# A change to a kernel

A Trainium2 kernel in Tile. Each change is traced through the code before it is run; then its result is given, and at the end why.

## The inputs

From the reference program:

~~~python
D_MODEL = 1024
BATCH = 1
SEQ = 512
DEPTH = 1
HQ_A = 8
HKV_A = 2
DH_A = 64
WINDOW = 128
BLOCK_A = 128
H_B = 4
DK_B = 128
DV_B = 256
GK_RANK = 16
GATE_NORMALIZER = 16.0
CHUNK_B = 64
SUB_B = 16
D_FF = 2816
CONV_W = 3
EPS = 1e-6
QA_W = HQ_A * DH_A
KVA_W = HKV_A * DH_A
QKB_W = H_B * DK_B
VB_W = H_B * DV_B
SPLITS = (QA_W, KVA_W, KVA_W, QKB_W, QKB_W, VB_W, VB_W, GK_RANK, D_MODEL, D_MODEL)
IN_W = QA_W + 2 * KVA_W + 2 * QKB_W + 2 * VB_W + GK_RANK + 2 * D_MODEL
kernel_name = "hybrid_swa_sink_gla_convffn"
_drawn_inputs = setup_inputs
def setup_inputs(seed: int = 0) -> dict:
    key = jax.random.key(seed)
    ks = jax.random.split(key, 17)
    nrm = lambda k, shape, scale: jax.random.normal(k, shape, jnp.float32) * scale
    return {
        "x": nrm(ks[0], (BATCH, SEQ, D_MODEL), 1.0),
        "ln_mix_g": 1.0 + nrm(ks[1], (DEPTH, D_MODEL), 0.05),
        "w_in": nrm(ks[2], (DEPTH, D_MODEL, IN_W), D_MODEL ** -0.5),
        "q_norm_g": 1.0 + nrm(ks[3], (DEPTH, DH_A), 0.05),
        "k_norm_g": 1.0 + nrm(ks[4], (DEPTH, DH_A), 0.05),
        "sinks": nrm(ks[5], (DEPTH, HQ_A), 1.0),
        "w_gk_up": nrm(ks[6], (DEPTH, GK_RANK, QKB_W), GK_RANK ** -0.5),
        "b_gk": nrm(ks[7], (DEPTH, QKB_W), 0.1),
        "gla_norm_g": 1.0 + nrm(ks[8], (DEPTH, DV_B), 0.05),
        "w_branch_a": nrm(ks[9], (DEPTH, QA_W, D_MODEL), QA_W ** -0.5),
        "w_branch_b": nrm(ks[10], (DEPTH, VB_W, D_MODEL), VB_W ** -0.5),
        "w_out": nrm(ks[11], (DEPTH, D_MODEL, D_MODEL), D_MODEL ** -0.5),
        "ln_ffn_g": 1.0 + nrm(ks[12], (DEPTH, D_MODEL), 0.05),
        "w_ffn_in": nrm(ks[13], (DEPTH, D_MODEL, 2 * D_FF), D_MODEL ** -0.5),
        "conv_w": nrm(ks[14], (DEPTH, CONV_W, D_FF), CONV_W ** -0.5),
        "conv_b": nrm(ks[15], (DEPTH, D_FF), 0.02),
        "w_ffn_out": nrm(ks[16], (DEPTH, D_FF, D_MODEL), D_FF ** -0.5),
    }
def setup_inputs(seed=0):
    import zlib
    import numpy as np
    out = dict(_drawn_inputs(seed))
    spreads = {}
    factors = {'q_norm_g': 8.0,
     'k_norm_g': 8.0,
     'sinks': 63.576,
     'b_gk': 3.686,
     'gla_norm_g': 3.405,
     'conv_b': 5.548}
    for name, (base, spread) in spreads.items():
        noise = np.random.default_rng([zlib.crc32(name.encode()), seed]).standard_normal(out[name].shape)
        drawn = base * np.exp(spread * noise) if base else spread * noise
        out[name] = jnp.asarray(drawn.astype(out[name].dtype))
    for name, factor in factors.items():
        out[name] = (out[name] * factor).astype(out[name].dtype)
    return out
~~~

## The kernel

This version passes the check below.

~~~python
from contextlib import ExitStack, contextmanager
import concourse.bass as bass
import concourse.tile as tile
from concourse import mybir
from concourse.masks import make_identity
from concourse._compat import with_exitstack
F32 = mybir.dt.float32
F32R = mybir.dt.float32r
U32 = mybir.dt.uint32
AF = mybir.ActivationFunctionType
ALU = mybir.AluOpType
AX = mybir.AxisListType.X
P = 128
S = 512
D = 1024
NB = S // P
KT = D // P
HQ, HKV, DH = 8, 2, 64
HB, DK, DV = 4, 128, 256
RANK = 16
FF = 2816
NF = FF // P
EPS = 1e-6
O_QA, O_KA, O_QB, O_KB, O_VB, O_RB, O_GK, O_GA, O_GB = 0, 512, 768, 1280, 1792, 2816, 3840, 3856, 4880
STAGES = (32, 8, 2, 1)
NEG = -1.0e30
WARM = 8
@with_exitstack
def hybrid_trunk(ctx: ExitStack, tc: tile.TileContext, x, ln_mix_g, w_in, q_norm_g, k_norm_g, sinks, w_gk_up,
                 b_gk, gla_norm_g, w_branch_a, w_branch_b, w_out, ln_ffn_g, w_ffn_in, conv_w, conv_b, w_ffn_out,
                 out):
    nc = tc.nc
    x, out = x[0], out[0]
    w_in, w_a, w_b, w_o, w_fi, w_fo = (w[0] for w in (w_in, w_branch_a, w_branch_b, w_out, w_ffn_in, w_ffn_out))
    const = ctx.enter_context(tc.tile_pool(name="const", bufs=1))
    wpool = ctx.enter_context(tc.tile_pool(name="wpool", bufs=1))
    apool = ctx.enter_context(tc.tile_pool(name="apool", bufs=1))
    tpool = ctx.enter_context(tc.tile_pool(name="tpool", bufs=1))
    psum = ctx.enter_context(tc.tile_pool(name="psum", bufs=1, space=bass.MemoryType.PSUM))
    uid = [0]
    def nm(s):
        uid[0] += 1
        return f"{s}_{uid[0]}"
    def ctile(shape, name, dt=F32):
        return const.tile(shape, dt, tag=name, name=name)
    def slot(name, dt=F32):
        return apool.tile([P, 2048], dt, tag="slot", name=nm(name), bufs=10)
    def tmp(shape, name, dt=F32):
        n = 1
        for d in shape[1:]:
            n *= d
        tag, size, bufs = ("t0", 16, 12) if n <= 16 else ("t2", 514, 8) if n <= 514 else ("t4", 1040, 3)
        t = tpool.tile([P, size], dt, tag=tag, name=nm(name), bufs=bufs)[0:shape[0], 0:n]
        if len(shape) == 4:
            return t.rearrange("p (a b c) -> p a b c", a=shape[1], b=shape[2])
        return v3(t, shape[1]) if len(shape) == 3 else t
    def bank(name="ps"):
        return psum.tile([P, 512], F32, tag="ps", name=nm(name), bufs=8)
    def v3(ap, a):
        return ap.rearrange("p (a b) -> p a b", a=a)
    def order(ins):
        return tc.keep_in_program_order(ins)
    def matmul(ps, lhsT, rhs, start, stop):
        order(nc.tensor.matmul(ps, lhsT, rhs, start=start, stop=stop))
    def transpose(ps, src, idn):
        order(nc.tensor.transpose(ps, src, idn))
    @contextmanager
    def in_order():
        traced = nc.cur_bb.bb.instructions
        first = len(traced)
        yield
        prev = {}
        for ins in traced[first:]:
            if ins.engine in prev:
                tc.add_manual_dep(ins, prev[ins.engine], mybir.DependencyInfo(
                    mybir.DependencyClass.NoSync, mybir.DependencyReason.DATA), reason="in_order")
            prev[ins.engine] = ins.name
    clock, streams, done, last = [0.0], [], set(), {}
    def step(s):
        try:
            s[0] = clock[0] + next(s[1])
        except StopIteration:
            streams.remove(s)
    def tick(us):
        clock[0] += us
        for s in list(streams):
            if s[0] <= clock[0]:
                step(s)
    def spawn(gen):
        streams.append([clock[0], gen])
        return streams[-1]
    def drain(s):
        while s in streams:
            step(s)
    xs = [slot("x01"), slot("x23")]
    xt = [v3(xs[b // 2], 2)[:, b % 2, :] for b in range(NB)]
    nc.sync.dma_start(xt[0], x[0:P, :])
    mix_rows, mix_row = tmp([KT, P], "mix_rows"), tmp([1, D], "mix_row")
    nc.sync.dma_start(mix_rows, ln_mix_g[0].rearrange("(k p) -> k p", p=P))
    nc.sync.dma_start(mix_row, ln_mix_g)
    ident = ctile([P, P], "ident")
    make_identity(nc, ident)
    neghalf = ctile([P, 16], "neghalf")
    nc.vector.memset(neghalf, -0.5)
    ones = tmp([1, P], "ones")
    nc.vector.memset(ones, 1.0)
    nc.scalar.activation(tmp([P, 16], "table"), neghalf, AF.Square)
    ps = bank("warm")
    for _ in range(WARM):
        matmul(ps[:, 0:P], ident, ident, True, True)
    mix_g = ctile([P, KT], "mix_g")
    r_col, r_row = ctile([P, NB], "r_col"), ctile([P, S], "r_row")
    ps = bank()
    transpose(ps[:, 0:KT], mix_rows[0:KT, 0:P], ident[0:KT, 0:KT])
    nc.vector.tensor_copy(mix_g, ps[:, 0:KT])
    R_CW, R_CB, R_BG, R_GN, R_Q, R_K, NR = 0, 66, 88, 92, 94, 95, 96
    prm = ctile([P, NR], "prm")
    sink = ctile([P, HQ], "sink")
    mask = {}
    def load_params():
        rows = tmp([P, P], "prm_rows")
        nc.sync.dma_start(rows[R_CW:R_CB, :], conv_w[0].rearrange("w (j p) -> (w j) p", p=P))
        nc.sync.dma_start(rows[R_CB:R_BG, :], conv_b[0].rearrange("(j p) -> j p", p=P))
        nc.sync.dma_start(rows[R_BG:R_GN, :], b_gk[0].rearrange("(j p) -> j p", p=P))
        nc.sync.dma_start(rows[R_GN:R_Q, :], gla_norm_g[0].rearrange("(j p) -> j p", p=P))
        for i in range(2):
            nc.sync.dma_start(rows[R_Q:R_K, i * DH:(i + 1) * DH], q_norm_g)
            nc.sync.dma_start(rows[R_K:NR, i * DH:(i + 1) * DH], k_norm_g)
        nc.sync.dma_start(sink, sinks.broadcast_to([P, HQ]))
        return rows
    def params(rows):
        ps = bank()
        transpose(ps[:, 0:NR], rows[0:NR, :], ident[0:NR, 0:NR])
        nc.vector.tensor_copy(prm, ps[:, 0:NR])
        nc.vector.tensor_scalar_mul(prm[:, R_Q:R_K], prm[:, R_Q:R_K], DH ** -0.5)
    def make_masks():
        low = ctile([P, P], "low")
        nc.gpsimd.memset(low, 1.0)
        nc.gpsimd.affine_select(out=low, in_=low, compare_op=ALU.is_ge, fill=0.0, base=0, pattern=[[-1, P]],
                                channel_multiplier=1)
        upp = ctile([P, P], "upp")
        nc.gpsimd.memset(upp, 1.0)
        nc.gpsimd.affine_select(out=upp, in_=upp, compare_op=ALU.is_ge, fill=0.0, base=0, pattern=[[1, P]],
                                channel_multiplier=-1)
        slow = ctile([P, P], "slow")
        nc.gpsimd.memset(slow, 1.0)
        nc.gpsimd.affine_select(out=slow, in_=slow, compare_op=ALU.is_ge, fill=0.0, base=-1, pattern=[[-1, P]],
                                channel_multiplier=1)
        for L in STAGES:
            per = 4 if L > 1 else 2
            ng = P // (per * L)
            m = ctile([P, per - 1, ng], f"smask{L}")
            nc.gpsimd.memset(m, 1.0)
            for j in range(per - 1):
                nc.gpsimd.affine_select(out=m[:, j, :], in_=m[:, j, :], compare_op=ALU.is_ge, fill=0.0, base=-j * L,
                                        pattern=[[-per * L, ng]], channel_multiplier=1)
                nc.gpsimd.affine_select(out=m[:, j, :], in_=m[:, j, :], compare_op=ALU.is_ge, fill=0.0,
                                        base=(j + 1) * L - 1, pattern=[[per * L, ng]], channel_multiplier=-1)
            mask[L] = m
        mask.update(low=low, upp=upp, slow=slow)
    units, chunks = [], []
    def unit(loads, shape):
        units.append((loads, shape, []))
        return len(units) - 1
    def chunk(u, sl, shape, mm):
        chunks.append((u, sl, shape, mm))
    loaded = {}
    def load(u):
        if u in loaded or u >= len(units):
            return
        loads, shape, _ = units[u]
        n = shape[0] * shape[1]
        t = wpool.tile([P, 2048], F32, tag="raw", name=nm("raw"), bufs=3)[:, :n]
        t = t.rearrange("p (a b) -> p a b", a=shape[0])
        for dst, src in loads:
            nc.sync.dma_start(t[:, :, dst[0]:dst[1]], src)
        loaded[u] = t
    split, o1 = {}, []
    def do_split(i):
        if i not in split and i < len(chunks):
            run(split_steps(i))
    def split_steps(i):
        u, sl, shape, _ = chunks[i]
        for uu in range(u, u + 3 if i > 1 else 2):
            load(uu)
        n = shape[0] * shape[1]
        src = loaded[u][:, sl[0], sl[1]]
        if i in o1:
            t = slot("wo1", F32R)
            h, l = t[:, 0:n], t[:, D:D + n]
        else:
            h = wpool.tile([P, 1088], F32R, tag="wh", name=nm("wh"), bufs=4)[:, :n]
            l = wpool.tile([P, 1088], F32R, tag="wl", name=nm("wl"), bufs=4)[:, :n]
        split[i] = h, l = [t.rearrange("p (a b) -> p a b", a=shape[0]) for t in (h, l)]
        half = shape[0] // 2 if i < 2 else shape[0]
        for k in range(0, shape[0], half):
            k = slice(k, k + half)
            nc.scalar.copy(h[:, k], src[:, k])
            nc.vector.tensor_sub(l[:, k], src[:, k], h[:, k].bitcast(F32))
            yield
    def mm3(ps, lh, ll, rh, rl, first, last):
        matmul(ps, lh, rh, first, False)
        matmul(ps, lh, rl, False, False)
        matmul(ps, ll, rh, False, last)
    def rstd(ss, n, scale, name, r=None):
        t = tmp([P, n], name + "_v")
        nc.vector.tensor_scalar(t, ss, scale, EPS, ALU.mult, ALU.add)
        r = tmp([P, n], name + "_r") if r is None else r
        nc.gpsimd.tensor_tensor(r, t, neghalf[:, 0:n], ALU.pow)
        return r
    def act_pair(tag):
        h = apool.tile([P, KT, S], F32R, tag=tag + "h", name=nm(tag + "h"), bufs=1)
        l = apool.tile([P, KT, S], F32R, tag=tag + "l", name=nm(tag + "l"), bufs=1)
        return h, l
    def norm(src, gain, out):
        ss = tmp([P, 1], "nss")
        nc.scalar.activation(out, src, AF.Square, accum_out=ss)
        r = rstd(ss, 1, 1.0 / D, "n")
        nc.vector.scalar_tensor_tensor(out, src, r, gain, ALU.mult, ALU.mult)
    def mix_steps(b):
        tok = slice(b * P, (b + 1) * P)
        H, L = (t[:, :, tok] for t in hT)
        pss = []
        for half in range(2):
            w = slice(half * 512, (half + 1) * 512)
            if b > 0:
                nc.vector.tensor_tensor(xg[b % 2][:, w], xt[b][:, w], mix_g_rows[half], ALU.mult)
                yield
            pss.append(bank())
            for i in range(4):
                c = slice((4 * half + i) * P, (4 * half + i + 1) * P)
                transpose(pss[half][:, i * P:(i + 1) * P], (xg[b % 2] if b else xt[b])[:, c], ident)
            yield
        for half in range(2):
            if b > 0:
                ks = slice(4 * half, 4 * half + 4)
                nc.scalar.copy(H[:, ks, :], v3(pss[half], 4))
                nc.vector.tensor_sub(L[:, ks, :], v3(pss[half], 4), H[:, ks, :].bitcast(F32))
            else:
                for i in range(4):
                    k = 4 * half + i
                    ps, g = pss[half][:, i * P:(i + 1) * P], mix_g[:, k:k + 1]
                    nc.scalar.mul(H[:, k, :], ps, g)
                    nc.vector.scalar_tensor_tensor(L[:, k, :], ps, g, H[:, k, :].bitcast(F32), ALU.mult, ALU.subtract)
            yield
    def mix_norm(b):
        ss = tmp([P, 1], "nss")
        nc.scalar.activation(tmp([P, D], "t4a"), xt[b], AF.Square, accum_out=ss)
        rstd(ss, 1, 1.0 / D, "n", r_col[:, b:b + 1])
    def transpose_steps(h, H, L, b):
        pss = [bank() for _ in range(2)]
        dst = [(slice(None), slice(4 * half, 4 * half + 4), slice(b * P, (b + 1) * P)) for half in range(2)]
        for half, ps in enumerate(pss):
            for i in range(4):
                k = 4 * half + i
                transpose(ps[:, i * P:(i + 1) * P], h[:, k * P:(k + 1) * P], ident)
        yield
        for d, ps in zip(dst, pss):
            nc.scalar.copy(H[d], v3(ps, 4))
            yield
        for d, ps in zip(dst, pss):
            nc.vector.tensor_sub(L[d], v3(ps, 4), H[d].bitcast(F32))
            yield
    def run(steps):
        for _ in steps:
            pass
    hT = act_pair("act")
    st = {}
    def tok_major(act, key, ncols, kts, first, last, evac):
        def mm(i):
            H, L = act()
            if first:
                st[key] = [bank() for _ in range(NB)]
            wh, wl = split[i]
            for j, k in enumerate(kts):
                for b in range(NB):
                    sl = (slice(None), k, slice(b * P, (b + 1) * P))
                    f, l_ = first and j == 0, last and j == len(kts) - 1
                    ps = st[key][b][:, 0:ncols]
                    mm3(ps, H[sl], L[sl], wh[:, j, :], wl[:, j, :], f, l_)
                    if l_:
                        evac(b, ps)
                    tick(3 * ncols / 2400)
            if last:
                done.add(key)
        return mm
    def col_major(act, kt, evac, ncol=1, toks=None):
        def mm(i):
            H, L = act()
            wh, wl = split[i]
            for c in range(ncol):
                ps = bank()
                for t0, t1 in toks or ((0, S),):
                    for k in range(kt):
                        w = slice(c * P, (c + 1) * P)
                        mm3(ps[:, t0:t1], wh[:, k, w], wl[:, k, w], H[:, k, t0:t1], L[:, k, t0:t1], k == 0,
                            k == kt - 1)
                        if k == kt - 1 and t1 == S:
                            evac(c, ps)
                        tick(3 * (t1 - t0) / 2400)
        return mm
    def win(c0, c1, k0=0, k1=KT, w=w_in):
        return w.rearrange("(k p) c -> p k c", p=P)[:, k0:k1, c0:c1]
    act_h = lambda: hT
    zk = slot("zk")[:, 0:NB * 272].rearrange("p (a b) -> p a b", a=NB)
    for u2 in range(2):
        u = unit([((0, 256), win(O_KA, O_QB, 4 * u2, 4 * u2 + 4)),
                  ((256, 272), win(O_GK, O_GA, 4 * u2, 4 * u2 + 4))], (4, 272))
        chunk(u, (slice(0, 4), slice(0, 272)), (4, 272), None)
    def kvg(b, half):
        ps = st["kvg", b] if half else bank()[:, 0:272]
        st["kvg", b] = ps
        wh, wl = split[half]
        for k in range(4):
            sl = (slice(None), 4 * half + k, slice(b * P, (b + 1) * P))
            mm3(ps, hT[0][sl], hT[1][sl], wh[:, k, :], wl[:, k, :], half + k == 0, half + k == 4)
        if half:
            nc.vector.tensor_scalar_mul(zk[:, b, :], ps, r_col[:, b:b + 1])
    def tok_group(act, key, w, c0, evac):
        for u2 in range(2):
            u = unit([((0, 512), win(c0, c0 + 512, 4 * u2, 4 * u2 + 4, w))], (4, 512))
            for c in range(2):
                k0 = 4 * u2 + 2 * c
                chunk(u, (slice(2 * c, 2 * c + 2), slice(0, 512)), (2, 512),
                      tok_major(act, key, 512, (k0, k0 + 1), k0 == 0, k0 == 6, evac))
    def col_group(act, w, c0, ntile, evac):
        for j in range(0, ntile, 2):
            u = unit([((0, 256), win(c0 + j * P, c0 + (j + 2) * P, 0, KT, w))], (KT, 256))
            for c in range(2):
                chunk(u, (slice(0, KT), slice(c * P, (c + 1) * P)), (KT, P),
                      col_major(act, KT, lambda _, ps, j=j + c: evac(j, ps)))
    zqs = []
    def zq(b):
        if not zqs:
            zqs.append(v3(slot("zq"), NB))
        return zqs[0][:, b, :]
    tok_group(act_h, "qa", w_in, O_QA, lambda b, ps: nc.scalar.mul(zq(b), ps, r_col[:, b:b + 1]))
    qk = []
    def qk_evac(which):
        def f(j, ps):
            if not qk:
                qk.extend(v3(slot("qk"), 2 * HB) for _ in range(2))
            for pair in range(2):
                o, t = qk[pair][:, HB * which + j, :], slice(256 * pair, 256 * pair + 256)
                if which == 0:
                    nc.vector.scalar_tensor_tensor(o, ps[:, t], DK ** -0.5, r_row[:, t], ALU.mult, ALU.mult)
                else:
                    nc.vector.tensor_tensor(o, ps[:, t], r_row[:, t], ALU.mult)
        return f
    col_group(act_h, w_in, O_QB, HB, qk_evac(0))
    col_group(act_h, w_in, O_KB, HB, qk_evac(1))
    vb_s = []
    def vb(b):
        if not vb_s:
            vb_s.extend((slot("vb01"), slot("vb23")))
        return v3(vb_s[b // 2], 2)[:, b % 2, :]
    for half in range(2):
        tok_group(act_h, f"vb{half}", w_in, O_VB + 512 * half,
                  lambda b, ps, half=half: nc.scalar.mul(vb(b)[:, half * 512:(half + 1) * 512], ps, r_col[:, b:b + 1]))
    gates = {}
    def gate(which, j):
        key = (which, j // 4)
        if key not in gates:
            gates[key] = v3(slot(f"gate{which}"), 4)
        return gates[key][:, j % 4, :]
    def gate_evac(which):
        def f(j, ps):
            nc.vector.tensor_tensor(gate(which, j), ps, r_row, ALU.mult)
        return f
    col_group(act_h, w_in, O_GA, KT, gate_evac("a"))
    yaT, ybT, mT, h2T = [], [], [], []
    n_a = len(chunks)
    for j in range(0, KT, 4):
        u = unit([((0, 512), win(j * P, (j + 4) * P, 0, 4, w_a))], (4, 512))
        for c in range(2):
            def evac_a(c2, ps, j=j + 2 * c):
                g = gate("a", j + c2)
                nc.vector.tensor_tensor(g, ps, g, ALU.mult)
            chunk(u, (slice(0, 4), slice(c * 256, (c + 1) * 256)), (4, 256), col_major(lambda: yaT, 4, evac_a, 2))
    col_group(act_h, w_in, O_GB, KT, gate_evac("b"))
    n_rb0 = len(chunks)
    def rb_evac(half):
        def f(b, ps):
            y = vb(b)[:, half * 512:(half + 1) * 512]
            s = tmp([P, 512], "t2a")
            r = r_col[:, b:b + 1]
            nc.scalar.activation(s, ps, AF.Sigmoid, scale=r)
            nc.vector.scalar_tensor_tensor(s, ps, r, s, ALU.mult, ALU.mult)
            nc.vector.tensor_tensor(y, y, s, ALU.mult)
        return f
    for half in range(2):
        tok_group(act_h, f"rb{half}", w_in, O_RB + 512 * half, rb_evac(half))
    n_rb = len(chunks)
    class Halves:
        def __init__(self, pair):
            self.pair = pair
        def __getitem__(self, sl):
            p, k, t = sl
            return self.pair[k // 4][p, k % 4, t]
    def evac_b(j, ps):
        if not mT:
            for n in ("mh", "ml"):
                mT.append([v3(slot(n, F32R), 4) for _ in range(2)])
        H, L = (m[j // 4][:, j % 4, :] for m in mT)
        g = gate("b", j)
        nc.vector.tensor_tensor(g, ps, g, ALU.mult)
        nc.vector.tensor_tensor(g, g, gate("a", j), ALU.add)
        nc.scalar.copy(H, g)
        nc.vector.tensor_sub(L, g, H.bitcast(F32))
    def branch_first(i):
        if i < n_rb + 3:
            return
        pss = [bank() for _ in range(4)]
        for half in range(2):
            if half:
                drain(busy["yb"])
            H, L = ybT[half]
            for c, ps in enumerate(pss):
                wh, wl = split[n_rb + c]
                for k in range(4):
                    kk = 4 * half + k
                    mm3(ps, wh[:, kk, :], wl[:, kk, :], H[:, k, :], L[:, k, :], kk == 0, kk == KT - 1)
                    tick(3 * S / 2400)
                if half:
                    evac_b(c, ps)
    act_y = lambda: (Halves([ybT[0][0], ybT[1][0]]), Halves([ybT[0][1], ybT[1][1]]))
    for j in range(0, KT, 2):
        u = unit([((0, 256), win(j * P, (j + 2) * P, 0, KT, w_b))], (KT, 256))
        for c in range(2):
            chunk(u, (slice(0, KT), slice(c * P, (c + 1) * P)), (KT, P), branch_first if j < 4 else
                  col_major(act_y, KT, lambda _, ps, j=j + c: evac_b(j, ps)))
    x1s = []
    def x1(b):
        return v3(x1s[b // 2], 2)[:, b % 2, :]
    act_m = lambda: (Halves(mT[0]), Halves(mT[1]))
    def out_evac(b, ps):
        y = x1(b)[:, 0:512]
        nc.vector.tensor_tensor(y, ps, y, ALU.add)
    tok_group(act_m, "o0", w_o, 0, out_evac)
    n_o0 = len(chunks)
    for u2 in range(2):
        u = unit([((0, 512), win(512, 1024, 4 * u2, 4 * u2 + 4, w_o))], (4, 512))
        for c in range(2):
            o1.append(len(chunks))
            def mm_o1(i, end=len(o1) == 4):
                if not end:
                    return
                H, L = act_m()
                for b in range(NB):
                    ps = bank()
                    for k in range(KT):
                        wh, wl = (t[:, k % 2, :] for t in split[o1[k // 2]])
                        sl = (slice(None), k, slice(b * P, (b + 1) * P))
                        mm3(ps, H[sl], L[sl], wh, wl, k == 0, k == KT - 1)
                        if b and k == 5:
                            run(transpose_steps(h, h2T[0], h2T[1], b - 1))
                    y = x1(b)[:, 512:1024]
                    nc.vector.tensor_tensor(y, ps, y, ALU.add)
                    h = tmp([P, D], "h2")
                    norm(x1(b), st["g2"], h)
                    do_split(i + 1 + b)
                st["h2"] = h
            chunk(u, (slice(2 * c, 2 * c + 2), slice(0, 512)), (2, 512), mm_o1)
    n_o = len(chunks)
    gT_s = []
    def gT(j):
        while len(gT_s) <= j // 4:
            gT_s.append(v3(slot("gT"), 4))
        return gT_s[j // 4][:, j % 4, :]
    conv = {}
    def evac_fa(j, ps):
        a = tmp([P, S + 2], "conva")
        nc.gpsimd.memset(a[:, 0:2], 0.0)
        nc.scalar.copy(a[:, 2:S + 2], ps)
        t = tmp([P, S], "t2a")
        col = lambda w: prm[:, R_CW + w * NF + j:R_CW + w * NF + j + 1]
        nc.scalar.activation(t, ps, AF.Identity, bias=prm[:, R_CB + j:R_CB + j + 1], scale=col(2))
        nc.vector.scalar_tensor_tensor(t, a[:, 1:S + 1], col(1), t, ALU.mult, ALU.add)
        nc.vector.scalar_tensor_tensor(t, a[:, 0:S], col(0), t, ALU.mult, ALU.add)
        nc.scalar.activation(t, t, AF.Silu)
        conv[j] = t
    def evac_fu(j, ps):
        nc.vector.tensor_tensor(gT(j), conv.pop(j), ps, ALU.mult)
    act_h2 = lambda: h2T
    def ffn_first(i):
        if i < n_o + 3:
            return
        pss = [bank() for _ in range(4)]
        for t0, t1 in ((0, 256), (256, S)):
            for c, ps in enumerate(pss):
                wh, wl = split[n_o + c]
                for k in range(KT):
                    mm3(ps[:, t0:t1], wh[:, k, :], wl[:, k, :], h2T[0][:, k, t0:t1], h2T[1][:, k, t0:t1], k == 0,
                        k == KT - 1)
                    if t0 == 0 and c == 2 and k == 0:
                        run(transpose_steps(st["h2"], h2T[0], h2T[1], NB - 1))
                if t0:
                    (evac_fa, evac_fu)[c % 2](c // 2, ps)
    for j in range(0, NF, 2):
        us = [unit([((0, 256), win(o + j * P, o + (j + 2) * P, 0, KT, w_fi))], (KT, 256)) for o in (0, FF)]
        for c in range(2):
            for u, ev in zip(us, (evac_fa, evac_fu)):
                chunk(u, (slice(0, KT), slice(c * P, (c + 1) * P)), (KT, P),
                      ffn_first if j == 0 else
                      col_major(act_h2, KT, lambda _, ps, j=j + c, ev=ev: ev(j, ps)))
    n_fi = len(chunks)
    fo_act = []
    def fo_split(j):
        if j < 2:
            H, L = tmp([P, S], "gh", F32R), tmp([P, S], "gl", F32R)
        else:
            if j == 2:
                fo_act.extend(act_pair("act"))
            H, L = (t[:, j % KT, :] for t in fo_act)
        nc.scalar.copy(H, gT(j))
        nc.vector.tensor_sub(L, gT(j), H.bitcast(F32))
        return H, L
    TAIL = 4
    fo = {}
    def fo_mm(i, j, b, half, wh, wl, H, L):
        ps = st["fo"][b][half]
        t, w = slice(b * P, (b + 1) * P), slice(half * 512, (half + 1) * 512)
        matmul(ps, H[:, t], wh[:, 0, w], start=j == 0, stop=False)
        matmul(ps, H[:, t], wl[:, 0, w], start=False, stop=False)
        matmul(ps, L[:, t], wh[:, 0, w], start=False, stop=j == NF - 1)
    def fo_chunk(j):
        def mm(i):
            if j == 0:
                st["fo"] = [[bank() for _ in range(2)] for _ in range(NB)]
            fo[j] = (i, j) + (split[i], fo_split(j))
            if j < NF - TAIL:
                for b in range(NB):
                    for half in range(2):
                        fo_mm(i, j, b, half, *split[i], *fo[j][3])
            elif j == NF - 1:
                for b in range(NB):
                    for half in range(2):
                        for jj in range(NF - TAIL, NF):
                            ii, _, (wh, wl), (H, L) = fo[jj]
                            fo_mm(ii, jj, b, half, wh, wl, H, L)
                        w = slice(half * 512, (half + 1) * 512)
                        o = tmp([P, 512], "t2a")
                        nc.vector.tensor_tensor(o, st["fo"][b][half], x1(b)[:, w], ALU.add)
                        nc.sync.dma_start(out[b * P:(b + 1) * P, w], o)
        return mm
    for j in range(0, NF, 2):
        u = unit([((0, D), w_fo.rearrange("(k p) c -> p k c", p=P)[:, j:j + 2, :])], (2, D))
        for c in range(2):
            chunk(u, (slice(c, c + 1), slice(0, D)), (1, D), fo_chunk(j + c))
    gla = {}
    def gla_gates():
        params(gla.pop("rows"))
        rb = tmp([P, NB, P], "rb")
        nc.vector.tensor_copy(rb, r_col.unsqueeze(2).broadcast_to([P, NB, P]))
        ps = bank()
        for b in range(NB):
            transpose(ps[:, b * P:(b + 1) * P], rb[:, b, :], ident)
        nc.vector.tensor_copy(r_row, ps)
        Bc = gla["B"] = v3(slot("bc"), HB)
        g3, w3, keep = tmp([P, NB, P], "g3"), tmp([P, S], "w3"), tmp([P, S], "keep")
        nc.gpsimd.memset(w3, 0.0)
        nc.gpsimd.memset(g3, 0.0)
        for i in range(3):
            nc.sync.dma_start(w3[32 * i:32 * i + RANK, :], w_gk_up[0])
            nc.gpsimd.tensor_copy(g3[:, :, 32 * i:32 * i + RANK], zk[:, :, 256:272])
        nc.gpsimd.memset(keep, 1.0)
        nc.gpsimd.memset(v3(keep, NB)[:, :, 0:1], 0.0)
        wst, gst = tmp([P, S], "wst", F32R), tmp([P, S], "gst", F32R)
        nc.scalar.copy(wst, w3)
        nc.vector.tensor_sub(wst[32:64, :], w3[32:64, :], wst[32:64, :].bitcast(F32))
        yield 2
        ps = bank()
        for b in range(NB):
            transpose(ps[:, b * P:(b + 1) * P], g3[:, b, :], ident)
        nc.scalar.copy(gst, ps)
        nc.vector.tensor_sub(gst[64:96, :], ps[64:96, :], gst[64:96, :].bitcast(F32))
        yield 3
        for h in range(HB):
            ps = bank()
            matmul(ps, wst[:, h * DK:(h + 1) * DK], gst, True, True)
            bias = prm[:, R_BG + h:R_BG + h + 1]
            a, m = tmp([P, S], "t2a"), tmp([P, S], "t2b")
            nc.scalar.activation(a, ps, AF.Abs, bias=bias)
            nc.vector.tensor_scalar(m, ps, bias, 0.0, ALU.add, ALU.min)
            nc.scalar.activation(a, a, AF.Exp, scale=-1.0)
            nc.scalar.activation(a, a, AF.Ln, bias=1.0)
            nc.vector.tensor_tensor(m, m, a, ALU.subtract)
            nc.vector.tensor_tensor_scan(Bc[:, h, :], keep, m, 0.0, ALU.mult, ALU.add)
            yield 4
    def gla_stream():
        scr = slot("scr")
        Sst = v3(scr[:, 0:D], HB)
        As = [v3(scr[:, D + 512 * i:D + 512 * (i + 1)], HB) for i in range(2)]
        def parts(n):
            t2 = slice(n % 2 * P, (n % 2 + 1) * P)
            return gla["B"][:, :, n * P:(n + 1) * P], qk[n // 2][:, 0:HB, t2], qk[n // 2][:, HB:2 * HB, t2]
        def stage(n, L):
            Bn, qn, kn = parts(n)
            per = 4 if L > 1 else 2
            group = lambda ap: ap.rearrange("p h (g t) -> p h g t", t=per * L)
            Bg, qg = group(Bn), group(qn)
            Q = [tmp([P, 2, 192], "stQ") for _ in range(2)]
            if L > 1:
                K = tmp([P, HB, P], "stK")
                Bl, Kl = (ap.rearrange("p h (a l) -> p h a l", l=L) for ap in (Bn, K))
                nc.vector.tensor_tensor(Kl, Bl[:, :, :, L - 1:L].broadcast_to([P, HB, P // L, L]), Bl, ALU.subtract)
                nc.scalar.activation(K, K, AF.Exp, scale=1.0 / 16.0)
                nc.gpsimd.tensor_tensor(K, K, kn, ALU.mult)
            else:
                K = kn
            c0 = 0 if L > 1 else P
            for i, q in enumerate(Q):
                hs = slice(2 * i, 2 * i + 2)
                v = q[:, :, c0:192].rearrange("p h (g t) -> p h g t", g=P // (per * L))
                cols = [(j, slice(sum(per - 1 - i for i in range(j)) * L, sum(per - 1 - i for i in range(j + 1)) * L))
                        for j in range(per - 1)]
                for j, c in cols:
                    t = slice((j + 1) * L, per * L)
                    r = Bg[:, hs, :, (j + 1) * L - 1:(j + 1) * L]
                    nc.vector.tensor_tensor(v[:, :, :, c], Bg[:, hs, :, t],
                                            r.broadcast_to([P, 2, P // (per * L), (per - 1 - j) * L]), ALU.subtract)
                nc.scalar.activation(q[:, :, c0:192], q[:, :, c0:192], AF.Exp, scale=1.0 / 16.0)
                for j, c in cols:
                    t = slice((j + 1) * L, per * L)
                    nc.gpsimd.tensor_tensor(v[:, :, :, c], v[:, :, :, c], qg[:, hs, :, t], ALU.mult)
                if L == 1:
                    nc.scalar.copy(q[:, :, 0:P], qn[:, hs, :])
            return K, Q, c0, cols
        seq = [(n, L) for n in range(NB) for L in STAGES]
        ahead = {}
        def prefetch(i):
            if i < len(seq):
                ahead[i] = stage(*seq[i])
        prefetch(0)
        yield 8
        for n in range(NB):
            Bn, qn, kn = parts(n)
            Bl = Bn[:, :, P - 1:P]
            A = As[n % 2]
            nc.gpsimd.memset(A, 0.0)
            kgT = None
            for s, L in enumerate(STAGES):
                i = n * len(STAGES) + s
                prefetch(i + 1)
                K, Q, c0, cols = ahead.pop(i)
                per = 4 if L > 1 else 2
                ng = P // (per * L)
                for x, q in enumerate(Q):
                    ps = bank()[:, 0:384].rearrange("p (h c) -> p h c", h=2)
                    for h in range(2):
                        matmul(ps[:, h, :], K[:, 2 * x + h, :], q[:, h, :], True, True)
                    Ah = A[:, 2 * x:2 * x + 2, :]
                    Ag = Ah.rearrange("p h (g t) -> p h g t", g=ng)
                    pg = ps[:, :, c0:192].rearrange("p h (g t) -> p h g t", g=ng)
                    if L == 1:
                        nc.vector.copy_predicated(Ah, ident.bitcast(U32).unsqueeze(1).broadcast_to([P, 2, P]),
                                                  ps[:, :, 0:P])
                    for j, c in cols:
                        m = mask[L].bitcast(U32)[:, j, :].unsqueeze(1).unsqueeze(3)
                        nc.vector.copy_predicated(Ag[:, :, :, (j + 1) * L:per * L],
                                                  m.broadcast_to([P, 2, ng, (per - 1 - j) * L]), pg[:, :, :, c])
                    if x == 0:
                        yield 1.2
                if s == 0 and n < NB - 1:
                    kg = tmp([P, HB, P], "kg")
                    nc.vector.tensor_tensor(kg, Bl.broadcast_to([P, HB, P]), Bn, ALU.subtract)
                    nc.scalar.activation(kg, kg, AF.Exp, scale=1.0 / 16.0)
                    nc.gpsimd.tensor_tensor(kg, kg, kn, ALU.mult)
                    dec = tmp([P, HB], "dec")
                    nc.scalar.activation(dec, Bl.rearrange("p h o -> p (h o)"), AF.Exp, scale=1.0 / 16.0)
                if s == 2 and n < NB - 1:
                    ps = bank()
                    for h in range(HB):
                        transpose(ps[:, h * P:(h + 1) * P], kg[:, h, :], ident)
                    kgT = tmp([P, HB, P], "kgT")
                    nc.scalar.copy(kgT, v3(ps, HB))
                if s == 2 and n > 0:
                    qg = tmp([P, HB, P], "qg")
                    nc.scalar.activation(qg, Bn, AF.Exp, scale=1.0 / 16.0)
                    nc.gpsimd.tensor_tensor(qg, qg, qn, ALU.mult)
                yield 2.4
            while "vb1" not in done:
                yield 0.5
            v = v3(vb(n), HB)
            ss = tmp([P, HB], "yss")
            sq = tmp([P, D], "t4a")
            pso = []
            for h2 in range(2):
                ps = bank()
                for h in range(2 * h2, 2 * h2 + 2):
                    o = ps[:, h % 2 * DV:(h % 2 + 1) * DV]
                    matmul(o, A[:, h, :], v[:, h, :], True, n == 0)
                    if n > 0:
                        matmul(o, qg[:, h, :], Sst[:, h, :], False, True)
                for h in range(2 * h2, 2 * h2 + 2):
                    o = ps[:, h % 2 * DV:(h % 2 + 1) * DV]
                    nc.scalar.activation(sq[:, h * DV:(h + 1) * DV], o, AF.Square, accum_out=ss[:, h:h + 1])
                    pso.append(o)
            if n < NB - 1:
                for h2 in range(2):
                    ps = bank()
                    for h in range(2 * h2, 2 * h2 + 2):
                        matmul(ps[:, h % 2 * DV:(h % 2 + 1) * DV], kgT[:, h, :], v[:, h, :], True, True)
                    for h in range(2 * h2, 2 * h2 + 2):
                        o = ps[:, h % 2 * DV:(h % 2 + 1) * DV]
                        if n == 0:
                            nc.scalar.copy(Sst[:, h, :], o)
                        else:
                            nc.vector.scalar_tensor_tensor(Sst[:, h, :], Sst[:, h, :], dec[:, h:h + 1], o,
                                                           ALU.mult, ALU.add)
            r = rstd(ss, HB, 1.0 / DV, "y")
            for h in range(HB):
                nc.vector.tensor_scalar_mul(v[:, h, :], pso[h], r[:, h:h + 1])
            yield 1
        done.add("gla")
    def yb_transpose(half):
        if half:
            ybT.append([t[:, 0:4, :] for t in act_pair("act")])
        else:
            ybT.append([v3(slot(s, F32R), 4) for s in ("ybh", "ybl")])
        H, L = ybT[half]
        for n in range(NB):
            ps = bank()
            for k in range(4):
                transpose(ps[:, k * P:(k + 1) * P], vb(n)[:, (4 * half + k) * P:(4 * half + k + 1) * P], ident)
            for e in range(2):
                dst = (slice(None), slice(e, 4, 2), slice(n * P, (n + 1) * P))
                src = v3(ps, 4)[:, e:4:2, :]
                g = prm[:, R_GN + e:R_GN + e + 1]
                nc.scalar.mul(H[dst], src, g)
                nc.vector.scalar_tensor_tensor(L[dst], src, g, H[dst].bitcast(F32), ALU.mult, ALU.subtract)
            yield 1.2
    def attn_norm(n):
        sq = tmp([P, 640], "t4a")
        nc.scalar.activation(sq[:, 0:512], zq(n), AF.Square)
        nc.scalar.activation(sq[:, 512:640], zk[:, n, 0:P], AF.Square)
        ss = tmp([P, HQ + HKV], "ass")
        nc.vector.tensor_reduce(ss, sq.rearrange("p (a b) -> p a b", b=DH), AX, ALU.add)
        r = rstd(ss, HQ + HKV, 1.0 / DH, "a")
        qn, kn = tmp([P, HQ, 2, DH], "qn"), tmp([P, HKV, 2, DH], "kn")
        nc.vector.tensor_tensor(qn, v3(zq(n), HQ).unsqueeze(2).broadcast_to([P, HQ, 2, DH]),
                                r[:, 0:HQ].unsqueeze(2).unsqueeze(3).broadcast_to([P, HQ, 2, DH]), ALU.mult)
        nc.vector.tensor_tensor(kn, v3(zk[:, n, 0:P], HKV).unsqueeze(2).broadcast_to([P, HKV, 2, DH]),
                                r[:, HQ:].unsqueeze(2).unsqueeze(3).broadcast_to([P, HKV, 2, DH]), ALU.mult)
        return qn, kn
    def attn_stream():
        kdT = slot("kdT", F32R).rearrange("p (k i t) -> p k i t", k=HKV, i=2)
        lowm = mask["low"].bitcast(U32).unsqueeze(1).broadcast_to([P, 2, P])
        twice = lambda t, c: t[:, c, :, :].rearrange("p i d -> p (i d)")
        nxt = attn_norm(0)
        yield 8
        for n in range(NB):
            qn, kn = nxt
            qaT = []
            for x in range(2):
                ps = bank()
                for c in range(4):
                    transpose(ps[:, c * P:(c + 1) * P], twice(qn, 4 * x + c), ident)
                q = tmp([P, 4, P], "qaT", F32R)
                nc.scalar.mul(q, v3(ps, 4), prm[:, R_Q:R_K])
                lo = slice(DH, P)
                nc.vector.scalar_tensor_tensor(q[lo], v3(ps[lo], 4), prm[lo, R_Q:R_K], q[lo].bitcast(F32), ALU.mult,
                                               ALU.subtract)
                qaT.append(q)
            ps = bank()
            for c in range(HKV):
                transpose(ps[:, c * P:(c + 1) * P], twice(kn, c), ident)
            h, l = (kdT[:, :, i, n * P:(n + 1) * P] for i in range(2))
            nc.scalar.mul(h, v3(ps[:, 0:256], HKV), prm[:, R_K:NR])
            nc.vector.scalar_tensor_tensor(l, v3(ps[:, 0:256], HKV), prm[:, R_K:NR], h.bitcast(F32), ALU.mult,
                                           ALU.subtract)
            cb = tmp([P, HQ, P + 2], "cb")
            if n == 0:
                nc.gpsimd.memset(cb[:, :, 0:P], NEG)
            nc.gpsimd.tensor_copy(cb[:, :, P:P + 1], sink.unsqueeze(2))
            yield 2.5
            k0 = max(0, n - 1)
            nk = (n + 1 - k0) * P
            for c in range(4):
                ps = v3(bank(), 2)
                for i in range(2):
                    h = 2 * c + i
                    for part in range(2):
                        matmul(ps[:, i, 0:nk], qaT[h // 4][:, h % 4, :], kdT[:, h // 4, part, k0 * P:(n + 1) * P],
                               part == 0, part == 1)
                dst = cb[:, 2 * c:2 * c + 2, 0:P]
                if n > 0:
                    nc.scalar.copy(dst, ps[:, :, 0:P])
                nc.vector.copy_predicated(dst, lowm, ps[:, :, nk - P:nk])
                if c % 2:
                    yield 0.6
            cbv = cb[:, :, 0:P + 1]
            m = tmp([P, HQ], "am")
            nc.vector.tensor_reduce(m, cbv, AX, ALU.max)
            nc.vector.tensor_tensor(cbv, cbv, m.unsqueeze(2).broadcast_to([P, HQ, P + 1]), ALU.subtract)
            nc.scalar.activation(cbv, cbv, AF.Exp)
            s = tmp([P, HQ], "as")
            nc.vector.tensor_reduce(s, cbv, AX, ALU.add)
            rs = tmp([P, HQ], "ars")
            nc.vector.reciprocal(rs, s)
            Pn = cb[:, :, 0:P]
            nc.vector.tensor_tensor(Pn, Pn, rs.unsqueeze(2).broadcast_to([P, HQ, P]), ALU.mult)
            if n < NB - 1:
                nxt = attn_norm(n + 1)
            yield 11
            Po, Pp = tmp([P, HQ, P], "Po"), n and tmp([P, HQ, P], "Pp")
            for g in range(2):
                ps = bank()
                for i in range(4):
                    transpose(ps[:, i * P:(i + 1) * P], Pn[:, 4 * g + i, :], ident)
                hs = slice(4 * g, 4 * g + 4)
                nc.vector.tensor_tensor(Po[:, hs, :], v3(ps, 4), mask["upp"].unsqueeze(1).broadcast_to([P, 4, P]),
                                        ALU.mult)
                if n > 0:
                    nc.vector.tensor_tensor(Pp[:, hs, :], v3(ps, 4),
                                            mask["slow"].unsqueeze(1).broadcast_to([P, 4, P]), ALU.mult)
                yield 1.6
            va = lambda b, k: zk[:, b, P + k * DH:P + (k + 1) * DH]
            yield 2
            for k in range(HKV):
                ps = bank()
                for i in range(2):
                    o = ps[i * DH:(i + 1) * DH, 0:256]
                    hs = slice(4 * k + i, 4 * k + 4, 2)
                    matmul(o, va(n, k), Po[:, hs, :], True, n == 0)
                    if n > 0:
                        matmul(o, va(n - 1, k), Pp[:, hs, :], False, True)
                nc.scalar.copy(v3(zq(n), 4)[:, 2 * k:2 * k + 2, :], v3(ps[:, 0:256], 2))
            yield 0.5
        yaT.extend(v3(slot(s, F32R), 4) for s in ("yah", "yal"))
        H, L = yaT
        for k in range(4):
            src = zqs[0].rearrange("p b (k t) -> p k b t", k=4)[:, k, :, :]
            nc.scalar.copy(v3(H[:, k, :], NB), src)
            nc.vector.tensor_sub(v3(L[:, k, :], NB), src, v3(H[:, k, :], NB).bitcast(F32))
            yield 1
        done.add("attn")
    def gate_sigmoids(which):
        for key in ((which, 0), (which, 1)):
            for j in range(4):
                g = gates[key][:, j, :]
                nc.scalar.activation(g, g, AF.Sigmoid)
                yield 2
    load(0)
    nc.sync.dma_start(xt[1], x[P:2 * P, :])
    load(1)
    for b in range(2, NB):
        nc.sync.dma_start(xt[b], x[b * P:(b + 1) * P, :])
    t = [mix_steps(b) for b in range(NB)]
    w = [split_steps(i) for i in range(2)]
    def go(*steps):
        for g in steps:
            next(g)
    xg = slot("xg")
    xg = [xg[:, 0:D], xg[:, D:2 * D]]
    mix_g_rows = []
    with in_order():
        go(t[0], t[0])
        for half in range(2):
            mix_g_rows.append(bank())
            matmul(mix_g_rows[half], ones, mix_row[:, half * 512:(half + 1) * 512], True, True)
        go(t[0], w[0], w[0], t[0])
        kvg(0, 0)
        mix_norm(0)
        go(t[1], t[1], t[1], t[1], t[1], t[1], w[1], w[1])
        kvg(1, 0)
        go(t[2], t[2], t[2], t[2])
        kvg(0, 1)
        mix_norm(1)
        go(t[2], t[2])
        kvg(1, 1)
        mix_norm(2)
        go(t[3], t[3], t[3], t[3], t[3], t[3])
        kvg(2, 0)
        kvg(2, 1)
        mix_norm(3)
        do_split(2)
        kvg(3, 0)
        kvg(3, 1)
        do_split(3)
        make_masks()
    busy = {}
    for i in range(len(chunks)):
        if i < 2:
            continue
        for k in range(3):
            do_split(i + k)
        if i == 2:
            gla["rows"] = load_params()
            busy["gates"] = spawn(gla_gates())
        if i == n_o0 - 4:
            x1s.extend((slot("x1a"), slot("x1b")))
            for b in range(NB):
                nc.sync.dma_start(x1(b), x[b * P:(b + 1) * P, :])
            st["g2"] = tmp([P, D], "g2")
            nc.sync.dma_start(st["g2"], ln_ffn_g.broadcast_to([P, D]))
        if i == n_o0:
            h2T.extend(act_pair("act"))
        if i == n_a:
            busy["siga"] = spawn(gate_sigmoids("a"))
            drain(busy["attn"])
            if "gla" not in busy:
                busy["gla"] = spawn(gla_stream())
        if i == n_rb0:
            busy["sigb"] = spawn(gate_sigmoids("b"))
        if i == n_rb0 + 3:
            drain(busy["gla"])
        if i == n_rb - 4:
            busy["yb"] = spawn(yb_transpose(0))
        if i == n_rb:
            drain(busy["yb"])
            busy["yb"] = spawn(yb_transpose(1))
        chunks[i][3](i)
        if "qa" in done and "attn" not in busy:
            busy["attn"] = spawn(attn_stream())
        if "vb0" in done and "gla" not in busy and busy["attn"] not in streams:
            drain(busy["gates"])
            busy["gla"] = spawn(gla_stream())
_INS = ["x", "ln_mix_g", "w_in", "q_norm_g", "k_norm_g", "sinks", "w_gk_up", "b_gk", "gla_norm_g", "w_branch_a",
        "w_branch_b", "w_out", "ln_ffn_g", "w_ffn_in", "conv_w", "conv_b", "w_ffn_out"]
_OUTS = [((1, 512, 1024), "float32")]
def kernel(**inputs):
    import numpy as _np
    import concourse.bacc as _bacc
    import concourse.tile as _tile
    from concourse import mybir as _mybir
    from concourse.bass_utils import run_bass_kernel_spmd as _run
    nc = _bacc.Bacc("TRN2", target_bir_lowering=False, num_devices=1)
    arrays, args = {}, []
    for name in _INS:
        a = _np.ascontiguousarray(inputs[name])
        arrays[f"in_{name}_dram"] = a
        args.append(nc.dram_tensor(f"in_{name}_dram", a.shape, _mybir.dt.from_np(a.dtype), kind="ExternalInput").ap())
    for i, (shape, dtype) in enumerate(_OUTS):
        dt = _mybir.dt.from_np(_np.dtype(dtype))
        args.append(nc.dram_tensor(f"out_{i}_dram", shape, dt, kind="ExternalOutput").ap())
    with _tile.TileContext(nc) as tc:
        hybrid_trunk(tc, *args)
    r = _run(nc, [arrays], core_ids=[0])
    return r.results[0]["out_0_dram"]
~~~

## The check

Each version is built for the chip and then run in the instruction-level simulator with its race detector on. The run must end, and the outputs must be finite and agree with the reference within bounds. A version can fail by a data race, a semaphore race, a deadlock, NaN or inf, wrong values, a read of memory that it has not written, or a refusal by the build. The simulator fills memory that was never written with NaN and refuses most reads of bytes that still belong to an earlier tile. Tile gives a tile its slot at its first write; tiles of one tag take their slots in the order in which the code first writes them, while other ready work may be reordered; a deadlock over slots is found when the kernel is built.

## Change 1, to the kernel above

~~~diff
--- before.py
+++ after.py
@@ -24,7 +24,6 @@
 O_QA, O_KA, O_QB, O_KB, O_VB, O_RB, O_GK, O_GA, O_GB = 0, 512, 768, 1280, 1792, 2816, 3840, 3856, 4880
 STAGES = (32, 8, 2, 1)
 NEG = -1.0e30
-WARM = 8
 @with_exitstack
 def hybrid_trunk(ctx: ExitStack, tc: tile.TileContext, x, ln_mix_g, w_in, q_norm_g, k_norm_g, sinks, w_gk_up,
                  b_gk, gla_norm_g, w_branch_a, w_branch_b, w_out, ln_ffn_g, w_ffn_in, conv_w, conv_b, w_ffn_out,
@@ -105,9 +104,11 @@
     ones = tmp([1, P], "ones")
     nc.vector.memset(ones, 1.0)
     nc.scalar.activation(tmp([P, 16], "table"), neghalf, AF.Square)
-    ps = bank("warm")
-    for _ in range(WARM):
-        matmul(ps[:, 0:P], ident, ident, True, True)
+    warm = bank("warm")
+    def fill(n):
+        for _ in range(n):
+            matmul(warm[:, 0:P], ident, ident, True, True)
+    fill(6)
     mix_g = ctile([P, KT], "mix_g")
     r_col, r_row = ctile([P, NB], "r_col"), ctile([P, S], "r_row")
     ps = bank()
@@ -237,10 +238,11 @@
                 nc.scalar.copy(H[:, ks, :], v3(pss[half], 4))
                 nc.vector.tensor_sub(L[:, ks, :], v3(pss[half], 4), H[:, ks, :].bitcast(F32))
             else:
-                for i in range(4):
-                    k = 4 * half + i
-                    ps, g = pss[half][:, i * P:(i + 1) * P], mix_g[:, k:k + 1]
+                ks = [(k, pss[half][:, k % 4 * P:(k % 4 + 1) * P], mix_g[:, k:k + 1])
+                      for k in range(4 * half, 4 * half + 4)]
+                for k, ps, g in ks:
                     nc.scalar.mul(H[:, k, :], ps, g)
+                for k, ps, g in ks:
                     nc.vector.scalar_tensor_tensor(L[:, k, :], ps, g, H[:, k, :].bitcast(F32), ALU.mult, ALU.subtract)
             yield
     def mix_norm(b):
@@ -859,24 +861,27 @@
         for half in range(2):
             mix_g_rows.append(bank())
             matmul(mix_g_rows[half], ones, mix_row[:, half * 512:(half + 1) * 512], True, True)
-        go(t[0], w[0], w[0], t[0])
+        go(t[0], w[0], w[0], t[1])
+        fill(2)
         kvg(0, 0)
+        go(t[1], t[1], t[1], t[0], w[1], w[1])
+        fill(2)
+        go(t[1], t[1])
         mix_norm(0)
-        go(t[1], t[1], t[1], t[1], t[1], t[1], w[1], w[1])
         kvg(1, 0)
         go(t[2], t[2], t[2], t[2])
         kvg(0, 1)
+        go(t[2], t[2])
         mix_norm(1)
-        go(t[2], t[2])
         kvg(1, 1)
-        mix_norm(2)
         go(t[3], t[3], t[3], t[3], t[3], t[3])
         kvg(2, 0)
         kvg(2, 1)
-        mix_norm(3)
+        mix_norm(2)
         do_split(2)
         kvg(3, 0)
         kvg(3, 1)
+        mix_norm(3)
         do_split(3)
         make_masks()
     busy = {}
~~~

### Trace

1. The hunks in order.
 - `WARM = 8` goes. No printed line uses it afterwards.
 - The warm-up loop becomes `warm = bank("warm")` with `fill(n)`: six matmuls here, and two later calls on the same "ps" tile.
 - `mix_steps` for b = 0 now issues four `nc.scalar.mul` into H and then four subtractions into L, on one PSUM bank per half.
 - The schedule in `in_order()` moves: steps of `t[0]`, `t[1]` and `w[1]`, two `fill(2)` calls, and all four `mix_norm` calls relative to `kvg`. This touches the "ps" banks, `xg`, `hT`, `split`, `r_col` and `zk`.

2. Is `fill` legal, and does it disturb another group? `matmul(warm[:, 0:P], ident, ident, True, True)` has SBUF operands, and `make_identity` writes `ident` before it. The output is [128,128] fp32, 512 bytes, in one bank. The Trainium skill's PSUM page says a first matmul clears the written bits of the whole bank in its quadrants. A "ps" tile is [P,512] fp32, which is 2048 bytes or exactly one bank, so no other live tile shares it. Nothing reads `warm`. This closes.

3. Does the longer life of `warm` exhaust the eight "ps" buffers?
 - First writes run: warm, the `mix_g` bank, A0, A1 (steps 1 and 2 of `t[0]`), M0, M1 (`mix_g_rows`), K0 (`kvg(0, 0)`), B0, B1 (`t[1]`), K1, C0, C1, D0, D1, K2, K3.
 - The first eight, through B0, fit without any release.
 - B1 is the ninth. The `mix_g` bank was released by `nc.vector.tensor_copy(mix_g, ps[:, 0:KT])`, issued before the block, so a slot comes back without any later instruction.
 - K1 is the tenth. A0 was released by step 3 of `t[0]`, before `kvg(0, 0)`. By then A1 has been evacuated by the fourth `t[0]` step, and the last `fill(2)` has passed.
 - At C0 and C1 the live banks are M0, M1, K0, K1, C0 and C1: six. D0 and D1 find K0 and K1 evacuated.
 No release needed by a first write lies behind that write in program order. The bank count closes with no cycle.

4. Do the generator steps still line up?
 - `mix_steps(0)` has four steps: transposes half 0, transposes half 1, evacuate 0, evacuate 1. The calls are two, one (`go(t[0], w[0], w[0], t[1])`), and one in `go(t[1], t[1], t[1], t[0], w[1], w[1])`: four.
 - `mix_steps(1)` has six: multiply, transpose, multiply, transpose, evacuate, evacuate. The calls are one, three and two: six.
 - `t[2]` gets four plus two, and `t[3]` gets six.
 - `w[0]` and `w[1]` get two each, since `half = shape[0] // 2` gives two passes.
 No `next` runs past the end.

5. Does the early `t[1]` step read unwritten bytes? It reads `xt[1]`, loaded by `nc.sync.dma_start(xt[1], ...)` before the block, and `mix_g_rows[0]`, written by the matmul with `ones` just above. `xg[1]` is next written by `t[3]`, after the `t[1]` transposes in program order, so Tile tracks that reuse. This closes.

6. Are the operands of each `kvg` half ready?
 - `kvg(0, 0)` reads k 0..3 of block 0 from step 3 of `t[0]`, and `split[0]` from `w[0]`.
 - `kvg(1, 0)` follows `go(t[1], t[1])`.
 - `kvg(0, 1)` needs k 4..7 of block 0, from step 4 of `t[0]`, and `split[1]`; both precede it.
 - `kvg(1, 1)` likewise; `kvg(2, ...)` follows all six steps of `t[2]`, and `kvg(3, ...)` all six of `t[3]`.
 The matmul operands close.

7. The regrouped loop in `mix_steps`: for half 0 the k values are 0, 1, 2, 3 and `k % 4 * P` gives 0, 128, 256, 384; for half 1, k runs 4..7 with the same columns. Each L subtraction still reads the H that its own k wrote. Values do not change. Tile orders the Scalar and Vector reads of a shared bank. This closes.

8. Does each `kvg(b, 1)` have its row scale? Its end is `nc.vector.tensor_scalar_mul(zk[:, b, :], ps, r_col[:, b:b + 1])`. The only writer of `r_col` is `rstd(ss, 1, 1.0 / D, "n", r_col[:, b:b + 1])` in `mix_norm(b)`, through the GpSimd `pow`.
 - b = 0: `mix_norm(0)` precedes `kvg(1, 0)` and so `kvg(0, 1)`. Written.
 - b = 1: `mix_norm(1)` stands just before `kvg(1, 1)`. Written.
 - b = 2: the new order is `kvg(2, 0)`, `kvg(2, 1)`, `mix_norm(2)`. Column 2 is read before its only write.
 - b = 3: `kvg(3, 1)` then `mix_norm(3)`. Column 3 likewise.

9. Could some ordering rescue column 2? Tile derives dependencies from program order. With the read traced first, the later `pow` is a write after a read and is made to wait for the multiply. `r_col` is a `ctile` under its own tag with `bufs=1`, and no memset covers it; columns 0 and 1 are other bytes. The tile does have a slot, from `mix_norm(0)`, so the build has an address for the read. On every schedule the multiply takes bytes 8..11 of the row in each partition with nothing in them.

10. What follows from the read? Memory that was never written holds NaN, so the [P,1] scalar would make all 272 columns of `zk[:, 2, :]` NaN, and the same for block 3. Those reach keys, values and gate inputs. The origin is the unwritten read itself; the NaN is its consequence. Which of the two is named depends on how that read is reported.

11. Remaining places: `do_split(2)` and `do_split(3)` keep their positions before the main loop. In the "t4" tag, the `t4a` tiles of `mix_norm` are each written and released within the call, and `mix_row` ends with the M1 matmul. `r_row` is built in `gla_gates` after all four `mix_norm` calls, so it is sound.

12. Weighing: the bank lifetime, the generator counts and the weight splits close. The certain fault is `kvg(2, 1)` reading `r_col[:, 2:3]` ahead of `mix_norm(2)`, met first, with block 3 repeating it. The forecast is a read of never-written memory, with NaN on the way as the nearest alternative naming.

Verdict before the run: it reads memory that it has not written, or goes out of bounds (chance of passing: 2 in 100).

### Result

The version read memory that it had not written, or went out of bounds.

~~~text
RuntimeError: Attempt to read data for sbuf tensor r_col_96 (id: 15) accessed memory that's uninitialized
~~~

## Trying a fix

Steps 8 and 9 found this fault. The `r_col` tensor in the message, `r_col_96`, is the row-scale tile: `kvg(2, 1)` reads column 2 before `mix_norm(2)` writes it, and `kvg(3, 1)` repeats the slip with column 3. Each norm must precede its block's second half.

~~~diff
--- before.py
+++ after.py
@@ -877,10 +877,10 @@
         go(t[3], t[3], t[3], t[3], t[3], t[3])
         kvg(2, 0)
+        mix_norm(2)
         kvg(2, 1)
-        mix_norm(2)
         do_split(2)
         kvg(3, 0)
+        mix_norm(3)
         kvg(3, 1)
-        mix_norm(3)
         do_split(3)
         make_masks()
~~~

Each of the four `r_col` columns is now written before the multiply that reads it, so Tile makes each multiply wait for the `pow`. The moved norms read `xt[2]` and `xt[3]`, already requested, and take no PSUM bank. Their `t4a` tiles are used only inside `mix_norm`, so three "t4" buffers suffice. The remaining risk is a fault elsewhere in the new schedule that the early stop hid; the counts of banks and generator steps make that unlikely. Chance of passing: 94 in 100.

The patched version passed the check.

The run confirms that norm 2 before `kvg(2, 1)` and norm 3 before `kvg(3, 1)` suffice; the patched version was not run on a chip. The patch cures the fault: each multiply now follows the write of its scale. It gives up the change's placing of both norms behind the second halves. Placing them before `kvg(2, 0)` and `kvg(3, 0)`, as in the starting kernel, would also supply the columns.

## Why change 1 failed

The rule comes from the check: bytes must be written before they are read. Tile takes the order of a read and a write from program order. Before the change, the norms of blocks 2 and 3 stood ahead of even the first halves of their blocks, which protected the multiply at the end of `kvg`.

A chip would be harmed too (not run): it raises no such refusal, and blocks 2 and 3 of `zk` would be scaled by whatever the SBUF bytes held.

The trace in hindsight. The forecast was right, and steps 8 and 9 decided it. The result settles step 10's doubt over naming: the unwritten read was reported, not a NaN.

One statement is false. Step 1 lists "all four `mix_norm` calls relative to `kvg`". Only `mix_norm(2)` and `mix_norm(3)` changed: before and after, `mix_norm(0)` lies between `kvg(0, 0)` and `kvg(1, 0)`, and `mix_norm(1)` between `kvg(0, 1)` and `kvg(1, 1)`. The bank order in step 3 and the generator counts in step 4 recount correctly, and the passing run of the patched version, which leaves both alone, agrees with them. Block 3 was mended in the same patch, so no run shows its fault alone. No step rested on left-out lines.

To carry over. When calls are reordered to fill an engine, list for each moved producer every reader hidden inside a neighbouring helper, such as the scale read at the end of `kvg(b, 1)`, and check that its write still comes first for each block.
